# A change to a kernel

A Trainium2 kernel in Tile. Each change is traced through the code before it is run; then its result is given, and at the end why.

## The inputs

From the reference program:

~~~python
D_MODEL = 1024
BATCH = 1
SEQ = 512
DEPTH = 2
CHUNK = 64
Q_BLOCK = 128
PLE_DIM = 256
RMS_EPS = 1e-6
SB_HEADS = 8
SB_HEAD_DIM = 64
SB_WIDTH = SB_HEADS * SB_HEAD_DIM
DA_HEADS = 4
DA_HEAD_DIM = 64
DA_V_DIM = 2 * DA_HEAD_DIM
DA_QK_WIDTH = DA_HEADS * 2 * DA_HEAD_DIM
DA_WIDTH = DA_HEADS * DA_V_DIM
ROPE_THETA = 500000.0
ROPE_DIM = DA_HEAD_DIM // 4
N_GROUPS = 4
EXPERTS_PER_GROUP = 8
N_EXPERTS = N_GROUPS * EXPERTS_PER_GROUP
TOP_K = 2
EXPERT_HIDDEN = 256
MOE_BLOCK = 256
IN_SIZES = (SB_WIDTH, SB_WIDTH, SB_WIDTH, DA_QK_WIDTH, DA_QK_WIDTH, DA_WIDTH, D_MODEL, D_MODEL)
IN_WIDTH = sum(IN_SIZES)
IN_OFFSETS = tuple(int(o) for o in np.cumsum(IN_SIZES)[:-1])
DEPTH_2 = 1
HEAD_DIM = 64
SCALE = HEAD_DIM ** -0.5
NEG_INF = -1e30
EPS = 1e-6
A_GROUPS = ((128, 1), (512, 4), (2048, 16))
A_HEADS_PER_GROUP = 4
A_HEADS = A_HEADS_PER_GROUP * len(A_GROUPS)
A_WIDTH = A_HEADS * HEAD_DIM
A_OUT = A_HEADS_PER_GROUP * HEAD_DIM
LRU_WIDTH = D_MODEL // 2
LRU_C = 8.0
def setup_inputs(seed=0):
    out = dict(first_inputs(seed))
    for name, value in second_inputs(seed + 1).items():
        if name != "x":
            out[name + "_2"] = value
    return out
def setup_inputs(seed=0):
    import zlib
    import numpy as np
    out = dict(_drawn_inputs(seed))
    spreads = {}
    factors = {'b_router_group': 3.354,
     'g_ple': 14.838,
     'lru_ba_2': 42.466,
     'lru_bx_2': 8.0,
     'b_router_expert': 2.726}
    for name, (base, spread) in spreads.items():
        noise = np.random.default_rng([zlib.crc32(name.encode()), seed]).standard_normal(out[name].shape)
        drawn = base * np.exp(spread * noise) if base else spread * noise
        out[name] = jnp.asarray(drawn.astype(out[name].dtype))
    for name, factor in factors.items():
        out[name] = (out[name] * factor).astype(out[name].dtype)
    return out
~~~

## The kernel

This version passes the check below. Parts that the changes do not touch are left out, as marked.

~~~python
import math
from contextlib import ExitStack
import numpy as np
import concourse.bass as bass
import concourse.tile as tile
from concourse import mybir
from concourse.bass import ds
F32 = mybir.dt.float32
F32R = mybir.dt.float32r
BF16 = mybir.dt.bfloat16
I32 = mybir.dt.int32
AF = mybir.ActivationFunctionType
OP = mybir.AluOpType
AX = mybir.AxisListType
PSUM = bass.MemoryType.PSUM
S, D = 512, 1024
EPS = 1e-6
NEG = -1e30
MAGIC = 12582912.0
EARLY = dict(then=0, rope=-30, cut=20, norm=0, trans=0, route=0, fold=0, y=0, gather=0, hs=0, dma=0)
RAW, WHL, NWU = 4, 6, 6
LM, LH, LF = 1, 1, 3
ROPE_FREQ = (1.0, 0.1939227432012558, 0.03760603070259094, 0.007292664609849453, 0.0014142135623842478,
             0.00027424818836152554, 5.3182957344688475e-05, 1.0313385246263351e-05)
ROPE_SWAP = [(i + 8) % 16 if i < 16 else i for i in range(32)]
CONST = {}
def _const_array():
    cols = []
    pos = 0
    def put(name, a):
        nonlocal pos
        a = np.asarray(a, np.float32)
        cols.append(a)
        CONST[name] = (pos, a.shape[1])
        pos += a.shape[1]
# ... lines 36 to 42 left out
    put("iota", np.tile(np.arange(256), (128, 1)))
    put("slot", i[:, None] + 128 * np.arange(18)[None, :])
    put("down4", np.tile([4, 3, 2, 1], (128, 1)))
    put("down8", np.tile(np.arange(8, 0, -1), (128, 1)))
    put("d64", np.tile(1984 - 64 * np.arange(32), (128, 1)))
    put("e64", np.tile(64 * np.arange(32), (128, 1)))
# ... lines 49 to 59 left out
def _bucket(d):
    if d < 16:
        return max(d, 0)
    big = np.log(np.float32(d) / np.float32(16)) / np.float32(math.log(2048 / 16)) * np.float32(16)
    return min(16 + int(big), 31)
REL = {}
# ... lines 66 to 79 left out
CONST_ARRAY = _const_array()
REL_ARRAY = _rel_array()
class Kern:
    def __init__(self, ctx, tc, A, out, dbg=None, stop=None):
        self.tc, self.nc, self.A, self.out = tc, tc.nc, A, out
        self.dbg, self.stop = dbg or {}, stop
        self.n = 0
        self.const = ctx.enter_context(tc.tile_pool(name="const", bufs=1))
        self.sb = ctx.enter_context(tc.tile_pool(name="sb", bufs=1))
        self.ps = ctx.enter_context(tc.tile_pool(name="ps", bufs=1, space=PSUM))
        self.dr = ctx.enter_context(tc.tile_pool(name="dr", bufs=1, space=bass.MemoryType.DRAM))
        self.ph, self.padded = None, set()
        ctx.callback(lambda: self.ph.close())
        self.phase("mix")
    PHASES = {"mix": dict(tmp=9, g=4, f16=2, reset=1), "moe": dict(y=1, gs=2, g=5, X=2, hid=2, wu=NWU)}
    def phase(self, name):
        if self.ph is not None:
            self.ph.close()
        self.ph = ExitStack()
        self.n += 1
        self.phsb = self.ph.enter_context(self.tc.tile_pool(name=f"{name}{self.n}", bufs=1, reuse_waits="tile"))
        self.phbufs, self.phname = dict(self.PHASES[name]), name
        self.padded = {x for x in self.padded if not x[0]}
    def ring(self, tag, shape, dt, skip=0):
        if tag == "raw":
            return self.t(tag, shape, dt, bufs=RAW)
        o = skip // 4
        t = self.t(tag, [128, 1152], dt, bufs=WHL)[:, o:o + int(np.prod(shape[1:]))]
        return t if len(shape) == 2 else t.rearrange({3: "p (a b) -> p a b", 4: "p (a b c) -> p a b c"}[len(shape)],
                                                     **dict(zip("ab", shape[1:-1])))
    PADS = {("sb", "q"): 320, ("sb", "raw"): 192, ("mix", "tmp"): 64, ("mix", "f16"): 256, ("mix", "g"): 320, ("moe", "g"): 128}
    def t(self, tag, shape, dt=F32, bufs=None):
        self.n += 1
        pad = self.PADS.get((self.phname if tag in self.phbufs else "sb", tag), 0)
        if pad and (tag in self.phbufs, tag) not in self.padded:
            self.padded.add((tag in self.phbufs, tag))
            pool = self.phsb if tag in self.phbufs else self.sb
            self.nc.gpsimd.memset(pool.tile([128, pad // 4], F32, name=f"pad_{self.n}")[:, 0:1], 0.0)
        if tag in self.phbufs:
            return self.phsb.tile(shape, dt, tag=tag, name=f"{tag}_{self.n}", bufs=self.phbufs[tag])
        return self.sb.tile(shape, dt, tag=tag, name=f"{tag}_{self.n}", bufs=bufs)
    BUFS = {"q": 12, "o": 8}
    def F4(self, shape, dt=F32, tag="tmp"):
        return self.t(tag, shape, dt, bufs=self.BUFS.get(tag))
    def small(self, shape, dt=F32):
        return self.t("small", shape, dt, bufs=16)
    def pst(self, tag, shape, bufs):
        self.n += 1
        return self.ps.tile(shape, F32, tag=tag, name=f"{tag}_{self.n}", bufs=bufs)
    def mmps(self, shape):
        return self.pst("mm", shape, 2)
    def cst(self, shape, dt=F32, name=None):
        self.n += 1
        return self.const.tile(shape, dt, name=f"c_{name or ''}{self.n}")
    def consts(self):
        nc = self.nc
        keep = CONST["keep"][1]
        c = self.cst([128, keep], name="all")
        nc.sync.dma_start(c, self.A["const"][:, 0:keep])
        self.c = {k: c[:, a:a + w] for k, (a, w) in CONST.items() if a < keep}
        self.ident = self.c["ident"]
# ... lines 141 to 153 left out
        self.before = self.cst([128, 128], BF16, name="before")
        nc.vector.tensor_copy(self.before, c["before"])
        self.onesb = self.cst([128, 128], BF16, name="onesb")
        nc.vector.tensor_scalar(self.onesb, c["nones"], -1.0, None, op0=OP.mult)
    def rope_tables(self):
# ... lines 159 to 165 left out
        self.trig = self.dr.tile([128, 2, S], F32, name="trig")
# ... lines 167 to 172 left out
        for o, q, add in ((cs[:, 0], 0.0, 0.0), (cs[:, 1], 0.25, math.pi / 2)):
# ... lines 174 to 186 left out
    def copyH(self, o, i, eng, scale=1.0):
        nc = self.nc
        if eng == "act":
            nc.scalar.activation(o, i, AF.Copy, scale=scale)
        elif isinstance(scale, float) and scale == 1.0:
            nc.vector.tensor_copy(o, i)
        else:
            nc.vector.tensor_scalar(o, i, scale, None, op0=OP.mult)
    def subL(self, o, i, h, eng, scale=1.0):
        nc = self.nc
        h = h.bitcast(F32)
        e = nc.gpsimd if eng == "pool" else nc.vector
        if not (isinstance(scale, float) and scale == 1.0):
            self.nc.vector.scalar_tensor_tensor(o, i, scale, h, op0=OP.mult, op1=OP.subtract)
        else:
            e.tensor_sub(o, i, h)
    def wload(self, src, a, b, eH="act", eL="dve", skip=0):
        raw = self.ring("raw", [128, a, b], F32)
        for d, ap in src:
            self.nc.sync.dma_start(raw if d is None else raw[:, :, d], ap)
        return self.wcut(raw, a, b, eH, eL, skip)
    def early(self, what):
        return self.tc.high_priority(EARLY[what])
    def wcut(self, raw, a, b, eH="act", eL="dve", skip=0):
        h, l = (self.ring("wh", [128, a, b], F32R, skip) for _ in range(2))
        with self.early("cut"):
            self.copyH(h, raw, eH)
            self.subL(l, raw, h, eL)
        return h, l
    def wk(self, w, c0, kh):
        return [(None, w[:, c0:c0 + 256].rearrange("(p k) c -> p k c", k=8)[:, kh * 4:kh * 4 + 4])]
    def wn(self, w, c0, kh):
        return [(None, w[kh * 512:kh * 512 + 512, c0:c0 + 256].rearrange("(k p) c -> p k c", p=128))]
    def mm3(self, ps, aH, aL, bH, bL, first, last):
        mm = self.nc.tensor.matmul
        mm(ps, aH, bH, start=first, stop=False, skip_group_check=True)
        mm(ps, aH, bL, start=False, stop=False, skip_group_check=True)
        mm(ps, aL, bH, start=False, stop=last, skip_group_check=True)
    def mm3_heads(self, z, q, k, qs, n, last=True):
        for i, (x, y) in enumerate(((0, 0), (0, 1), (1, 0))):
            for m in range(2):
                r = slice(64 * m, 64 * m + 64)
                self.nc.tensor.matmul(z[:, m, :n], q[r, x, qs], k[r, y, :n], start=i == 0, stop=last and i == 2,
                                      skip_group_check=True)
    def load_x(self, src, between=()):
        xs = []
        for tt in range(4):
            x = self.F4([128, D], tag="q")
            self.nc.sync.dma_start(x, src[tt * 128:(tt + 1) * 128, :])
            xs.append(x)
            if tt < len(between):
                between[tt]()
        return xs
    def bcast(self, src, n):
        return bass.AP(tensor=src.tensor, offset=src.offset, ap=[[0, 128], [1, n]])
    def gbcast(self, g):
        t = self.F4([128, D])
        self.nc.sync.dma_start(t, self.bcast(g, D))
        return t
# ... lines 246 to 260 left out
    def squares(self, x, c, out):
        self.nc.scalar.activation(self.t("reset", [128, 256]), x[:, c * 256:c * 256 + 256], AF.Square,
                                  accum_out=out)
# ... lines 264 to 278 left out
    def scale_rows(self, h, x, r, gb):
        self.nc.vector.scalar_tensor_tensor(h.rearrange("t k p -> t p k"), x.rearrange("t (p k) -> t p k", k=8), r,
                                            gb.rearrange("t (p k) -> t p k", k=8), op0=OP.mult, op1=OP.mult)
    def stats(self, xs):
        ss = self.t("ss", [128, 4, 4], bufs=1)
        return ss, lambda c, tt: self.squares(xs[tt], c, ss[:, tt, c:c + 1])
    def two_norms(self, xs, g1, g2, dst):
# ... lines 286 to 289 left out
        hs = []
        def then(c, tt):
            cs = slice(c * 256, c * 256 + 256)
            nc.gpsimd.tensor_mul(ps[tt][:, cs], xs[tt][:, cs], b1[:, cs])
            self.squares(xs[tt], c, ss[:, tt, 0, c:c + 1])
            self.squares(ps[tt], c, ss[:, tt, 1, c:c + 1])
            if c == 3:
                s = self.small([128, 2])
                nc.vector.reduce_sum(s, ss[:, tt], axis=AX.X)
                nc.vector.scalar_tensor_tensor(s[:, 1:2], s[:, 0:1], EPS, s[:, 1:2], op0=OP.mult, op1=OP.add)
                h = self.F4([128, 8, 128])
                self.scale_rows(h, ps[tt], self.rstd(s[:, 1:2], D, eps=EPS * EPS), b2)
                hs.append(h)
                nc.scalar.activation(xs[tt], ps[tt], AF.Copy, scale=self.rstd(s[:, 0:1], D))
                nc.sync.dma_start(dst[tt * 128:tt * 128 + 128, :], xs[tt])
        return then, hs
    def transpose_h(self, h, tt, hT):
        nc = self.nc
        ps = self.pst("z", [128, 8, 128], 2)
        sl = slice(tt * 128, (tt + 1) * 128)
        with self.early("trans"):
            for i in range(8):
                nc.tensor.transpose(ps[:, i, :], h[:, i, :], self.ident)
            for half, o in enumerate(hT):
                p = ps[:, half * 4:half * 4 + 4]
                nc.scalar.activation(o[:, 0, :, sl], p, AF.Copy)
                nc.vector.tensor_sub(o[:, 1, :, sl], p, o[:, 0, :, sl].bitcast(F32))
    def new_hT(self):
        return [self.t("f16", [128, 2, 4, S], F32R) for _ in range(2)]
    def norm_T(self, xs, g, gb=None, then=None, ss=None, hs=None, lag=1):
        if hs is None:
            gb = self.gbcast(g) if gb is None else gb
# ... lines 322 to 324 left out
        for tt in range(4):
# ... lines 326 to 331 left out
        return hT
    def hk(self, hT, k, hl, sl=slice(None)):
        return hT[k // 4][:, hl, k % 4, sl]
    def proj_f(self, hT, w, c0, eL="dve"):
        ps = [self.mmps([128, S]) for _ in range(2)]
        for kh in range(2):
            wc = self.wload(self.wk(w, c0, kh), 4, 256, eL=eL)
            for mt in range(2):
                sl = slice(mt * 128, (mt + 1) * 128)
                for k in range(4):
                    self.mm3(ps[mt], wc[0][:, k, sl], wc[1][:, k, sl], hT[kh][:, 0, k], hT[kh][:, 1, k],
                             kh == 0 and k == 0, kh == 1 and k == 3)
        return ps
    def split_ps(self, o, ps, scale=1.0, eL="dve"):
        self.copyH(o[:, 0], ps, "act", scale)
        self.subL(o[:, 1], ps, o[:, 0], eL, scale)
    def tanh_half(self, o, i):
        self.last_tanh = self.nc.scalar.activation(o, i, AF.Tanh, scale=0.5)
    def after(self, ins, first):
        self.tc.add_manual_dep(ins.ins, first.ins.name, mybir.DependencyInfo(
            mybir.DependencyClass.NoSync, mybir.DependencyReason.DATA), reason="activation tables")
    def log_table(self, behind):
        self.pre = self.nc.scalar.preload_act_table_set("natural_log_exp_and_others")
        self.after(self.pre, behind)
    def dump(self, name, ap):
        if name in self.dbg:
            self.nc.sync.dma_start(self.dbg[name], ap)
    def dump_f(self, name, tiles):
        if name in self.dbg:
            for i, o in enumerate(tiles):
                t = self.F4([128, S])
                self.nc.vector.tensor_add(t, o[:, 0].bitcast(F32), o[:, 1].bitcast(F32))
                self.nc.sync.dma_start(self.dbg[name][i * 128:(i + 1) * 128], t)
    def proj_qk(self, hT, w, cols, scale, rope=False):
        nc = self.nc
        r = []
# ... lines 368 to 409 left out
    def all_of(self, f, *a):
        r = []
        for _ in f(*a, r):
            pass
        return r
    def sb_mask(self, e, n):
        e = e[:, :, n - 128:n]
        self.nc.gpsimd.affine_select(out=e, in_=e, pattern=[[0, 2], [-1, 128]],
                                     compare_op=OP.is_gt, fill=0.0, base=0, channel_multiplier=1)
    def weigh(self, po, v, vc, w):
        nk = w[0].shape[1]
        for x, y in ((0, 0), (1, 0), (0, 1)):
            for kt in range(nk):
                self.nc.tensor.matmul(po, v[kt // 2][:, x, kt % 2, vc], w[y][:, kt, :], start=x + y + kt == 0,
                                      stop=y == 1 and kt == nk - 1, skip_group_check=True)
# ... lines 425 to 506 left out
        for tt in range(4):
# ... lines 508 to 511 left out
        for tt in range(4):
# ... lines 513 to 516 left out
    def lam(self, l, lam_init):
# ... lines 518 to 530 left out
        return s[:, 0:1], g
    def add_out(self, xs, lhs, w, cfn, then=None):
        nc = self.nc
        for c in range(4):
# ... lines 535 to 545 left out
    def mix(self, l, x_src, xs, gb=None, ss=None):
# ... lines 547 to 572 left out
        def gate(c):
            g = [self.F4([128, 2, S], tag="g") for _ in range(2)]
            for i in range(2):
                for mt, ps in enumerate(self.proj_f(hT, w, 3072 + i * 1024 + c * 256)):
                    self.tanh_half(g[mt][:, i], ps)
            return g
# ... lines 579 to 609 left out
        xs = self.load_x(x_src)
        self.add_out(xs, mg, A["w_o"][l], self.wn, self.router(l, xs))
        return xs
    def router(self, l, xs):
# ... lines 614 to 628 left out
        hs = []
# ... lines 630 to 633 left out
        pz = None
        todo = []
        def turn(c, tt):
# ... lines 637 to 642 left out
            if tt == 3 or c == 3 and tt == 1:
                sl = slice(0, S) if c < 3 else slice(tt * 128 - 128, tt * 128 + 128)
                o = xT[c // 2][:, :, c % 2 * 2:c % 2 * 2 + 2, sl]
                nc.scalar.activation(o[:, 0], pz[:, :, sl], AF.Copy)
                nc.vector.tensor_sub(o[:, 1], pz[:, :, sl], o[:, 0].bitcast(F32))
                todo.append((3, lambda: logits(c, sl, o)))
        def logits(c, sl, o):
            for j in range(2):
                self.mm3(lt[:, sl], wrs[:, 0, 2 * c + j], wrs[:, 1, 2 * c + j], o[:, 0, j], o[:, 1, j],
                         c == 0 and j == 0, c == 3 and j == 1)
        def then(c, tt):
            nonlocal todo
            now = [f for n, f in todo if n == 1]
            todo = [(n - 1, f) for n, f in todo if n > 1]
            for f in now:
                f()
            todo.append((1, lambda: turn(c, tt)))
            if c == 3 and tt == 3:
                while todo:
                    todo.sort(key=lambda x: -x[0])
                    todo.pop()[1]()
            cs = slice(c * 256, c * 256 + 256)
            turned = lambda a: a.rearrange("t (p k) -> t p k", k=8)
            nc.gpsimd.tensor_mul(xg[tt][:, :, c * 32:c * 32 + 32].rearrange("t k p -> t p k"), turned(xs[tt][:, cs]),
                                 turned(gb[:, cs]))
            self.squares(xs[tt], c, ss[:, tt, c:c + 1])
            if c == 3:
                s = self.small([128, 1])
                nc.vector.reduce_sum(s, ss[:, tt], axis=AX.X)
                self.rstd(s, D, r[:, tt:tt + 1])
                hs.append([self.F4([128, 8, 128], F32R, "o") for _ in range(2)])
                if tt < 2:
                    self.copyH(hs[tt][0], xg[tt], "act", r[:, tt:tt + 1])
                    self.subL(hs[tt][1], xg[tt], hs[tt][0], "dve", r[:, tt:tt + 1])
        return then
    def moe_route(self, l, xs):
        A, nc = self.A, self.nc
        v = nc.vector
        lt, r, hs, xg = self.routed
        rel = self.rel_parts if l == 0 else None
        R = self.F4([128, 1024], tag="g")
        R2 = self.F4([128, 1024], tag="g")
        off = [0, 0]
        def cut(n, which=0):
            t = (R, R2)[which][:, off[which]:off[which] + n]
            off[which] += n
            assert off[which] <= 1024
            return t
# ... lines 691 to 695 left out
        for tt in (2, 3):
            self.after(nc.scalar.activation(hs[tt][0], xg[tt], AF.Copy, scale=r[:, tt:tt + 1]), first)
        ps = self.mmps([128, 4, 36])
        for tt in range(4):
# ... lines 700 to 711 left out
        def first_max(x, mx, n, wt, tmp, oh):
            v.tensor_tensor(tmp, x, b4(mx, n), op=OP.is_equal)
            v.tensor_mul(tmp, tmp, wt[:, None, :].to_broadcast([128, 4, n]))
            m2 = c4()
            v.reduce_max(m2, tmp, axis=AX.X)
            v.tensor_tensor(oh, tmp, b4(m2, n), op=OP.is_equal)
# ... lines 718 to 720 left out
        pr = cut(128).rearrange("p (t g e) -> p t g e", t=4, g=4)
# ... lines 722 to 730 left out
        E = cut(256, 1).rearrange("p (i t g e) -> p i t g e", i=2, t=4, g=4)
# ... lines 732 to 736 left out
        cp = self.mmps([128, 2, 4, 32])
        mm = nc.tensor.matmul
        mm(cp[:, 0], self.before, Eb, start=True, stop=False, skip_group_check=True)
        for tt in range(3):
            mm(cp[:, 0, tt + 1:], self.onesb, Eb[:, tt:tt + 1, :].to_broadcast([128, 3 - tt, 32]), start=False,
               stop=tt == 2, skip_group_check=True)
        for tt in range(4):
            mm(cp[:, 1, 0], self.onesb, Eb[:, tt], start=False, stop=tt == 3, skip_group_check=True)
        e64 = self.c["e64"]
        nb, oe, dl = cut(32, 1), self.t("oe", [128, 32], bufs=1), cut(32, 1)
        v.tensor_scalar(nb, cp[:, 1, 0], 1.0 / 64, -1.0 / 64 - 31.5 / 64, op0=OP.mult, op1=OP.add)
        v.tensor_scalar(nb, nb, MAGIC, MAGIC, op0=OP.add, op1=OP.subtract)
        v.tensor_scalar(nb, nb, 0.0, None, op0=OP.max)
        v.tensor_tensor_scan(oe, nb, nb, 0.0, op0=OP.add, op1=OP.bypass)
        it = self.t("ovt", [1, 32], I32, bufs=1)
        v.tensor_scalar(it[:, 16:17], oe[0:1, 31:32], -1.0, 0.0, op0=OP.add, op1=OP.max)
        v.tensor_sub(dl, oe, nb)
        v.scalar_tensor_tensor(dl, dl, 64.0, self.c["d64"], op0=OP.mult, op1=OP.add)
        V, W = (cut(128, 1).rearrange("p (t e) -> p t e", t=4) for _ in range(2))
        v.tensor_add(W, cp[:, 0], e64[:, None, :].to_broadcast([128, 4, 32]))
        v.scalar_tensor_tensor(V, cp[:, 0], 64.0, dl[:, None, :].to_broadcast([128, 4, 32]), op0=OP.is_ge, op1=OP.mult)
        v.tensor_add(V, V, W)
        v.tensor_mul(Ef, Ef, V[:, None].to_broadcast([128, 2, 4, 32]))
        G = self.t("gates", [128, 4, 4], bufs=1)
        v.reduce_sum(G[:, :, 2:4].rearrange("p t i -> p i t"), Ef, axis=AX.X)
        ge, gp, es = c16(), c4(), c4()
        v.tensor_sub(ge, gl, b4(gm, 4))
        nc.scalar.activation(ge, ge, AF.Exp)
        v.reduce_sum(gp, ge, axis=AX.X)
        v.reciprocal(gp, gp)
        v.tensor_sub(sel, sel, b4(m1, 8))
        v.tensor_sub(m2, m2, m1)
        nc.scalar.activation(sel, sel, AF.Exp)
        nc.scalar.activation(m2, m2, AF.Exp)
        v.reduce_sum(es, sel, axis=AX.X)
        v.reciprocal(es, es)
        v.tensor_mul(m2, m2, es)
        v.tensor_add(m1, m2, es)
# ... lines 775 to 779 left out
        GHL = self.t("ghl", [128, 4, 2, 3], F32R, bufs=1)
# ... lines 781 to 783 left out
        v.tensor_copy(d[:, :, 2], G[:, :, 2])
        v.tensor_copy(GHL[:, :, 0], d)
        last = v.tensor_sub(GHL[:, :, 1], d, GHL[:, :, 0].bitcast(F32))
        for tt in (2, 3):
            self.after(v.scalar_tensor_tensor(hs[tt][1], xg[tt], r[:, tt:tt + 1], hs[tt][0].bitcast(F32), op0=OP.mult,
                                              op1=OP.subtract), last)
        return hs, G, GHL, oe, it
    def moe(self, l, xs):
        A, nc = self.A, self.nc
        v = nc.vector
        mm = lambda *a, **k: nc.tensor.matmul(*a, **k, skip_group_check=True)
        wg, wu, wd = A["w_exp_gate"][l], A["w_exp_up"][l], A["w_exp_down"][l]
        pk = lambda w: w.rearrange("(p k) c -> p k c", k=8)
        NG = 17
        ne = lambda g: 1 if g == NG - 1 else 2
        if l == 0:
            self.rel_parts = self.rel_loads()
        IN, OUT = {}, {}
        for g, tags in ((0, ("raw", "raw", "wh", "wh")), (1, ("q",) * 4)):
            for c in range(4):
                for i in range(2):
                    t = self.F4([128, 2, 2, 256], tag="q") if tags[c] == "q" else self.ring(tags[c], [128, 2, 2, 256], F32)
                    for j, w in enumerate((wg, wu)):
                        nc.sync.dma_start(t[:, j], pk(w[2 * g + i])[:, 2 * c:2 * c + 2])
                    for k in range(2):
                        IN[g, i, 2 * c + k] = t[:, :, k]
        hs, G, GHL, oe, it = self.moe_route(l, xs)
        steps, up, dn = [], {}, {}
        for g in range(NG + 1):
            if g < NG:
                up[g] = len(steps)
                steps.append(("up", g))
            if g > 0:
                if g == NG:
                    steps.append(None)
                dn[g - 1] = len(steps)
                steps.append(("dn", g - 1))
        N = len(steps)
        extra = []
        def weights(g, i):
            if g < NG - 1:
                return wg[2 * g + i], wu[2 * g + i], wd[2 * g + i]
            if not extra:
                e = nc.values_load(it[0:1, 0:1], engines=[mybir.EngineType.SP], min_val=0, max_val=31,
                                   skip_runtime_bounds_check_because="one of the 32 experts")
                extra.extend(w[ds(e, 1)].rearrange("o a b -> (o a) b") for w in (wg, wu, wd))
            return extra
        way_in = [(g, h, i) for g in range(2, NG) for h in range(2) for i in range(ne(g))]
        way_out = [(g, k, i) for g in range(NG) for k in range(2) for i in range(ne(g))]
        out_tags = ("wh",) * 2 + ("raw",) * 4 + ("wh",) * 4
        loads, nout = {}, [0]
        def load_in():
            if way_in:
                g, h, i = way_in.pop(0)
                t = self.t("wu", [128, 2, 4, 256])
                for j, w in enumerate(weights(g, i)[:2]):
                    nc.sync.dma_start(t[:, j], pk(w)[:, 4 * h:4 * h + 4])
                for k in range(4):
                    IN[g, i, 4 * h + k] = t[:, :, k]
                loads.setdefault((up[g], 4 * h + 3), []).append(load_in)
        def load_out():
            if way_out:
                g, k, i = way_out.pop(0)
                tag = out_tags[nout[0] % 10]
                nout[0] += 1
                t = OUT[g, i, k] = self.ring(tag, [128, 1024], F32)
                nc.sync.dma_start(t, weights(g, i)[2][k * 128:k * 128 + 128])
                loads.setdefault((dn[g], 2 * k + 1), []).append(load_out)
        self.phase("moe")
        OHs, GSs, Xs, SG, Y, OHT, HID, PS = {}, {}, {}, {}, {}, {}, {}, {}
        todo = {}
        def at(s, *fs):
            todo.setdefault(max(s, 0), []).extend(fs)
        def gather_oh(u, tt):
            if tt == 0:
                pr = G[:, :, 2:4]
                if u > 0:
                    pr = self.small([128, 4, 2])
                    nc.vector.tensor_scalar(pr, G[:, :, 2:4], -256.0 * u, None, op0=OP.add)
                OHs[u] = self.F4([128, 4, 256], F32R, "g"), pr
            OH, pr = OHs[u]
            io = self.c["iota"]
            v.tensor_scalar(OH[:, tt], io, pr[:, tt, 0:1], None, op0=OP.is_equal)
            v.scalar_tensor_tensor(OH[:, tt], io, pr[:, tt, 1:2], OH[:, tt].bitcast(F32), op0=OP.is_equal, op1=OP.add)
        def gather_gates(u):
            OH = OHs[u][0]
            pg = self.pst("tp", [128, 2, 2, 3], 1)
            for p in range(2):
                for tt in range(4):
                    mm(pg[:, p], OH[:, tt, p * 128:p * 128 + 128], GHL[:, tt], start=p == 0 and tt == 0, stop=tt == 3)
            def gates():
                gs = self.small([128, 2, 4])
                v.tensor_copy(gs[:, :, 0:3], pg[:, :, 1])
                v.tensor_add(gs[:, :, 0:3], gs[:, :, 0:3], pg[:, :, 0])
                for p in range(2):
                    v.scalar_tensor_tensor(gs[:, p, 3:4], gs[:, p, 2:3], self.c["slot"][:, 2 * u + p:2 * u + p + 1],
                                           gs[:, p, 0:1], op0=OP.is_equal, op1=OP.mult)
                v.tensor_add(gs[:, :, 3], gs[:, :, 3], gs[:, :, 1])
                GSs[u] = gs[:, :, 3]
            return gates
        def gather_rows(u, kk):
            OH = OHs[u][0]
            if kk == 0:
                Xs[u] = self.t("X", [128, 8, 256])
            n = 128 * min(2, NG - 2 * u)
            pz = self.pst("z", [128, 2, 256], 2)
            for k in range(2):
                for hl in range(2):
                    for tt in range(4):
                        mm(pz[:, k, 0:n], hs[tt][hl][:, kk * 2 + k], OH[:, tt, 0:n],
                           start=k == 0 and hl == 0 and tt == 0, stop=hl == 1 and tt == 3)
            return lambda: nc.scalar.copy(Xs[u][:, kk * 2:kk * 2 + 2, 0:n], pz[:, :, 0:n])
        def back(u, p):
            n = 64 * ne(2 * u + p)
            if p == 0:
                oh = self.F4([128, 2, 512], F32R, "g")
                OHT[2 * u], OHT[2 * u + 1] = oh[:, 0], oh[:, 1]
            tp = self.pst("tp", [128, 4, 128], 1)
            for tt in range(4):
                nc.tensor.transpose(tp[0:n, tt], OHs[u][0][:, tt, p * 128:p * 128 + n].bitcast(F32), self.ident)
            return lambda: nc.scalar.copy(OHT[2 * u + p][0:n], tp[0:n].rearrange("p t s -> p (t s)"))
        def gate(g, part):
            u, p = divmod(g, 2)
            r = slice(0, 64 * ne(g))
            if part == 0:
                SG[g] = self.t("gs", [128, 256])
                self.tanh_half(SG[g][r], PS["a", g][r, 0])
            else:
                sg, pa = SG[g], PS["a", g]
                v.scalar_tensor_tensor(sg[r], sg[r], 1.0, pa[r, 0], op0=OP.add, op1=OP.mult)
                v.scalar_tensor_tensor(sg[r], sg[r], GSs[u][r, p:p + 1], pa[r, 1], op0=OP.mult, op1=OP.mult)
        def hidden(g):
            n = 64 * ne(g)
            th = self.pst("tp", [128, 2, n], 1)
            for k in range(2):
                nc.tensor.transpose(th[:, k], SG[g][0:n, k * 128:k * 128 + 128], self.ident[0:n, 0:n])
            hid = HID[g] = self.t("hid", [128, 2, n])
            return lambda: nc.scalar.copy(hid, th)
        def rows(g, x):
            n = 64 * ne(g)
            py = PS["y", g][0:n]
            if x == 0:
                Y[g] = self.F4([128, 1024], F32R, "q"), self.F4([128, 1024], F32R, "q")
                self.copyH(Y[g][0][0:n], py, "act")
            else:
                self.subL(Y[g][1][0:n], py, Y[g][0][0:n], "dve")
        def combine(gs, tt, h):
            po = self.pst("o", [128, 512], 1)
            cs = slice(h * 512, h * 512 + 512)
            for g in gs:
                n = 64 * ne(g)
                for x in range(2):
                    mm(po, OHT[g][0:n, tt * 128:tt * 128 + 128], Y[g][x][0:n, cs], start=g == gs[0] and x == 0,
                       stop=g == gs[-1] and x == 1)
            return lambda: v.tensor_add(xs[tt][:, cs], xs[tt][:, cs], po)
        def fold(ps):
            o = self.t("y", [64, ps.shape[1]])
            nc.scalar.copy(o, ps[64:128])
            return o, lambda: v.tensor_add(o, o, ps[0:64])
        def folded(key, g, ps, then):
            o, add = fold(ps)
            def rest():
                add()
                PS[key, g] = o if key == "y" else o.rearrange("p (j c) -> p j c", j=2)
                then()
            return rest
        def work(s):
# ... lines 951 to 969 left out
            else:
                py = PS["y", g] = self.pst("z", [128, 1024], 2)
                n = 2 * ne(g)
                for j in range(n):
                    for i in range(2):
                        k, q, e = (j // 2, j % 2, i) if two else (i, j, 0)
                        cs = slice(q * 512, q * 512 + 512)
                        mm(py[64 * i:64 * i + 64, cs], HID[g][:, k, 64 * e:64 * e + 64], OUT[g, e, k][:, cs],
                           start=k == 0 or not two, stop=k == 1 or not two)
                    for f in loads.pop((s, j), ()):
                        f()
                if two:
# ... lines 982 to 985 left out
        for u in range(1, 9):
            at(max(4 * u - 3, 1), lambda u=u: gather_gates(u))
        def back_rows(y):
            for j in range(7):
                for x in range(4):
                    at(min(4 * j + 6 + x, N), lambda j=j, x=x: combine((2 * j, 2 * j + 1), x, y))
        back_rows(0)
        for u in range(9):
            for x in range(4):
                if u:
                    at(max(4 * u - 4 + x, 1), lambda u=u, x=x: gather_rows(u, x))
                if x < 2 and 2 * u + x < NG:
                    at(max(4 * u - 2 + x, 1 + x), lambda u=u, x=x: back(u, x))
        back_rows(1)
        for u in range(1, 9):
            for tt in range(4):
                at(4 * u - 6 + tt // 2, lambda u=u, tt=tt: gather_oh(u, tt))
        self.moe_overflow(l, xs, hs, G, it, oe)
        for n in range(10):
            if n < 2:
                load_out()
            if n < NWU:
                load_in()
        for tt in range(4):
            gather_oh(0, tt)
        for kk in range(4):
            gather_rows(0, kk)()
        gather_gates(0)()
        self.moe_blocks(oe, it)
        for k in (3, 7):
            loads.setdefault((0, k), []).extend([load_out] * 4)
        ET = mybir.EngineType
        with self.tc.manual_schedule(engines={ET.PE, ET.Activation, ET.DVE, ET.Pool}):
            for s in range(N + 8):
                for f in todo.pop(s, ()):
                    f = f()
                    if callable(f):
                        f()
                if s < N and steps[s]:
                    work(s)
            assert not todo and not way_in and not way_out
        for t0 in (0, 2):
            po = [self.pst("z", [128, 2, 512], 2) for _ in range(2)]
            for g in range(14, NG):
                for tt in (t0, t0 + 1):
                    for h in range(2):
                        for x in range(2):
                            mm(po[tt - t0][:, h], OHT[g][0:64 * ne(g), tt * 128:tt * 128 + 128],
                               Y[g][x][0:64 * ne(g), h * 512:h * 512 + 512], start=g == 14 and x == 0, stop=g == NG - 1 and x == 1)
            for tt in (t0, t0 + 1):
                v.tensor_add(xs[tt], xs[tt], po[tt - t0].rearrange("p h c -> p (h c)"))
        self.phase("mix")
    def moe_blocks(self, oe, it):
        v = self.nc.vector
        ft = self.t("y", [1, 16, 32])
        v.tensor_tensor(ft, oe[0:1, None, :].to_broadcast([1, 16, 32]),
                        self.c["iota"][0:1, 0:16, None].to_broadcast([1, 16, 32]), op=OP.is_le)
        fe = self.small([1, 16])
        v.reduce_sum(fe, ft, axis=AX.X)
        v.tensor_scalar(it[:, 0:16], fe, 31.0, None, op0=OP.min)
    def moe_overflow(self, l, xs, hs, G, it, oe):
        A, nc = self.A, self.nc
        v = nc.vector
        mm = lambda *a, **k: nc.tensor.matmul(*a, **k, skip_group_check=True)
        ws = [A[n][l] for n in ("w_exp_gate", "w_exp_up", "w_exp_down")]
        base = self.t("ovb", [128, 1], bufs=1)
        v.memset(base, 2112.0)
        n = nc.values_load(it[0:1, 16:17], min_val=0, max_val=15,
                           skip_runtime_bounds_check_because="1024 rows make at most 16 blocks past the first")
        with self.tc.For_i(0, n) as i:
            self.moe_blocks(oe, it)
            e = nc.values_load(it[0:1, ds(i + 1, 1)], engines=[mybir.EngineType.SP], min_val=0, max_val=31,
                               skip_runtime_bounds_check_because="a block belongs to one of the 32 experts")
            wg, wu, wd = [w[ds(e, 1)].rearrange("o a b -> (o a) b") for w in ws]
            pr = self.small([128, 4, 2])
            v.tensor_scalar(pr, G[:, :, 2:4], base, None, op0=OP.subtract)
            OH = self.F4([128, 4, 64], F32R, "g")
            io = self.c["iota"][:, 0:64]
            for tt in range(4):
                v.tensor_scalar(OH[:, tt], io, pr[:, tt, 0:1], None, op0=OP.is_equal)
                v.scalar_tensor_tensor(OH[:, tt], io, pr[:, tt, 1:2], OH[:, tt].bitcast(F32), op0=OP.is_equal, op1=OP.add)
            pg = self.pst("o", [64, 4], 1)
            for tt in range(4):
                mm(pg, OH[:, tt].bitcast(F32), G[:, tt, 0:4], start=tt == 0, stop=tt == 3)
            gs = self.small([64, 4])
            v.tensor_scalar(gs[:, 0:1], pg[:, 2:3], base[0:64], None, op0=OP.subtract)
            v.tensor_tensor(gs[:, 0:1], gs[:, 0:1], self.c["slot"][0:64, 0:1], op=OP.is_equal)
            v.tensor_mul(gs[:, 1:2], pg[:, 0:1], gs[:, 0:1])
            v.tensor_scalar(gs[:, 0:1], gs[:, 0:1], 0.0, None, op0=OP.is_equal)
            v.tensor_mul(gs[:, 2:3], pg[:, 1:2], gs[:, 0:1])
            v.tensor_add(gs[:, 1:2], gs[:, 1:2], gs[:, 2:3])
            v.tensor_scalar(gs[:, 1:2], gs[:, 1:2], 0.5, None, op0=OP.mult)
            X = self.t("X", [128, 8, 64])
            pz = self.pst("z", [128, 8, 64], 2)
            for k in range(8):
                for hl in range(2):
                    for tt in range(4):
                        mm(pz[:, k], hs[tt][hl][:, k], OH[:, tt], start=k + hl + tt == 0, stop=hl == 1 and tt == 3)
            nc.scalar.copy(X, pz)
            pa = self.mmps([128, 2, 256])
            for h in range(2):
                w = self.t("wu", [128, 2, 4, 256])
                for j, a in enumerate((wg, wu)):
                    nc.sync.dma_start(w[:, j], a.rearrange("(p k) c -> p k c", k=8)[:, 4 * h:4 * h + 4])
                for k in range(4):
                    r = slice(k % 2 * 64, k % 2 * 64 + 64)
                    mm(pa[r], X[:, 4 * h + k], w[:, :, k], start=h == 0 and k < 2, stop=h == 1 and k > 1)
            gu = self.t("y", [64, 2, 256])
            nc.scalar.copy(gu, pa[64:128])
# ... lines 1095 to 1105 left out
            for k in range(2):
                w = self.t("wu", [128, 1024])
                nc.sync.dma_start(w, wd[k * 128:k * 128 + 128])
                for h in range(2):
                    cs = slice(h * 512, h * 512 + 512)
                    mm(py[64 * k:64 * k + 64, cs], hid[:, k], w[:, cs], start=True, stop=True)
            y = self.t("y", [64, 1024])
            nc.scalar.copy(y, py[64:128])
# ... lines 1114 to 1130 left out
    def ple_rows(self, l):
# ... lines 1132 to 1135 left out
        for tt in range(4):
# ... lines 1137 to 1144 left out
        for tt in range(4):
# ... lines 1146 to 1154 left out
        return pw
    def ple(self, l, xs, then=None):
        A, nc = self.A, self.nc
        hT = self.norm_T(xs, A["g_ple"][l])
# ... lines 1159 to 1174 left out
    def rel_loads(self):
        A, nc = self.A, self.nc
        rb = self.F4([128, 20])
        nc.vector.memset(rb[32:33], NEG)
        nc.sync.dma_start(rb[0:32], A["rel_bias_2"])
        oh = [self.F4([33, 1024]) for _ in range(2)]
        nr = REL_ARRAY.shape[1]
        nc.sync.dma_start(oh[0], A["rel"][:, 0:1024])
        nc.sync.dma_start(oh[1][:, 0:nr - 1024], A["rel"][:, 1024:nr])
        return rb, oh
    def rel_tables(self, rb, oh):
        nc = self.nc
        self.rel = {}
        for name, h0, nh in (("c", 12, 8), ("a0", 0, 4), ("a1", 4, 4), ("a2", 8, 4)):
# ... lines 1189 to 1198 left out
            d = self.dr.tile([nh, n + 1], F32, name=f"rel_{name}")
            nc.sync.dma_start(d[:, 0:n], b[:, 0:n])
            self.rel[name] = (d, n + 1)
    def rel_tile(self, name, h0, n, tag):
        d, pitch = self.rel[name]
        ap = d[:]
        w = self.ring("raw", [128, 2, n], F32) if tag == "raw" else self.F4([128, 2, n], tag=tag)
        self.nc.sync.dma_start(w, bass.AP(tensor=ap.tensor, offset=ap.offset + h0 * pitch,
                                          ap=[[1, 128], [pitch, 2], [1, n]]))
        return w
# ... lines 1209 to 1379 left out
    def lru(self, hT, w, between, after):
        A, nc = self.A, self.nc
        v = nc.vector
        pr = self.F4([32, 128])
# ... lines 1384 to 1388 left out
        P = self.t("lrup", [128, 8, 4], bufs=1)
# ... lines 1390 to 1485 left out
        return oB
    def hybrid(self, x_src, hs=None):
        A, nc = self.A, self.nc
        w = A["w_in_2"][0]
# ... lines 1490 to 1508 left out
        def gate(c, i):
            g = gates[c, i] = self.F4([128, 2, S], tag="g")
            for mt, ps in enumerate(self.proj_f(hT, w, 4864 + i * 1024 + c * 256, "pool")):
                self.tanh_half(g[:, mt], ps)
        oA = []
        def between(i):
            if i == 0:
                self.dilated_weights(lse)
            else:
                oA.extend(self.dilated_sum(lse, ogs))
# ... lines 1519 to 1543 left out
        xs = self.load_x(x_src)
        ss, then = self.stats(xs)
        self.add_out(xs, mg, A["w_out_2"][0], self.wn, then)
        return xs, ss
    def ffn(self, xs, ss, then):
        A, nc = self.A, self.nc
        wg, wd = A["w_gu_2"][0], A["w_down_2"][0]
# ... lines 1551 to 1565 left out
        def add(c, tt, acc):
            cs = slice(c * 256, c * 256 + 256)
            nc.vector.tensor_add(xs[tt][:, cs], xs[tt][:, cs], acc)
            then(c, tt)
# ... lines 1570 to 1590 left out
        for tt in range(4):
# ... lines 1592 to 1597 left out
    def last_norm(self, xs, g, dst):
# ... lines 1599 to 1601 left out
        ps = [self.F4([128, D], tag=tag) for tag in ("o", "o", "g", "g")]
        def then(c, tt):
            cs = slice(c * 256, c * 256 + 256)
            self.squares(xs[tt], c, ss[:, tt, c:c + 1])
            (nc.gpsimd if c < 3 else nc.vector).tensor_mul(ps[tt][:, cs], xs[tt][:, cs], gb[:, cs])
            if c == 3:
                s = self.small([128, 1])
                nc.vector.reduce_sum(s, ss[:, tt], axis=AX.X)
                r = self.rstd(s, D)
                nc.scalar.activation(ps[tt][:, 0:512], ps[tt][:, 0:512], AF.Copy, scale=r)
                nc.vector.tensor_scalar(ps[tt][:, 512:1024], ps[tt][:, 512:1024], r, None, op0=OP.mult)
                nc.sync.dma_start(dst[tt * 128:tt * 128 + 128, :], ps[tt])
        return then
def build(tc, A, out, dbg=None, stop=None):
    with ExitStack() as ctx:
        K = Kern(ctx, tc, A, out, dbg, stop)
        def dump(name, xs):
            for tt in range(4):
                K.dump(f"{name}_{tt}", xs[tt])
        def spill(name, xs):
            d = K.dr.tile([S, D], F32, name=name)
            for tt in range(4):
                K.nc.sync.dma_start(d[tt * 128:tt * 128 + 128, :], xs[tt])
            return d
        gb = []
        first = K.load_x(A["x"][0], (lambda: gb.append(K.gbcast(A["g_mix"][0])), K.consts))
        src, xs, ss = A["x"][0], first, None
        for l in range(2):
# ... lines 1630 to 1635 left out
            else:
                src = K.dr.tile([S, D], F32, name="x_2")
# ... lines 1638 to 1643 left out
        xs, ss = K.hybrid(src, hs)
        dump("y1", xs)
        K.ffn(xs, ss, K.last_norm(xs, A["g_final_2"], out))
_INS = ['x', 'p', 'positions', 'g_mix', 'w_in', 'lam_q1', 'lam_k1', 'lam_q2', 'lam_k2', 'g_subln', 'w_br_a',
# ... lines 1648 to 1651 left out
def kernel(**inputs):
# ... lines 1653 to 1658 left out
    aps = {n: nc.dram_tensor(n, a.shape, mybir.dt.from_np(a.dtype), kind="ExternalInput").ap()
           for n, a in arrays.items()}
    A = {n: aps[f"in_{n}_dram"] for n in _INS}
    A["const"], A["rel"] = aps["const_dram"], aps["rel_dram"]
    out = nc.dram_tensor("out_0_dram", (1, S, D), F32, kind="ExternalOutput").ap()
# ... lines 1664 to 1668 left out
~~~

## The check

Each version is built for the chip and then run in the instruction-level simulator with its race detector on. The run must end, and the outputs must be finite and agree with the reference within bounds. A version can fail by a data race, a semaphore race, a deadlock, NaN or inf, wrong values, a read of memory that it has not written, or a refusal by the build. The simulator fills memory that was never written with NaN and refuses most reads of bytes that still belong to an earlier tile. Tile gives a tile its slot at its first write; tiles of one tag take their slots in the order in which the code first writes them, while other ready work may be reordered; a deadlock over slots is found when the kernel is built. The race detector takes semaphore waits and drains, with what follows from them, as order. Queue order serves between TensorE's matmuls and transposes, except in the row-tile case below; on another engine it does not order a compute instruction's write after an earlier compute instruction's read, whatever the distance. It also counts as data races, when nothing orders them, two engines on one PSUM bank and 32-partition quadrant, reads included; two matmuls from different row tiles of one tiling mode into one bank and quadrant; and two Pool instructions in which different Q7 cores both read or both write the same 16 partitions, the cores being counted from each operand's start partition. A wait on an engine's compute instruction covers its earlier compute instructions. Most reads of SBUF or PSUM bytes last written under another tensor's name are refused, padding included.

## Change 1, to the kernel above

~~~diff
--- before.py
+++ after.py
@@ -675,7 +675,7 @@
                     self.copyH(hs[tt][0], xg[tt], "act", r[:, tt:tt + 1])
                     self.subL(hs[tt][1], xg[tt], hs[tt][0], "dve", r[:, tt:tt + 1])
         return then
-    def moe_route(self, l, xs):
+    def moe_route(self, l, xs, then):
         A, nc = self.A, self.nc
         v = nc.vector
         lt, r, hs, xg = self.routed
@@ -759,6 +759,8 @@
         v.tensor_mul(Ef, Ef, V[:, None].to_broadcast([128, 2, 4, 32]))
         G = self.t("gates", [128, 4, 4], bufs=1)
         v.reduce_sum(G[:, :, 2:4].rearrange("p t i -> p i t"), Ef, axis=AX.X)
+        self.positions = G
+        then()
         ge, gp, es = c16(), c4(), c4()
         v.tensor_sub(ge, gl, b4(gm, 4))
         nc.scalar.activation(ge, ge, AF.Exp)
@@ -807,7 +809,19 @@
                         nc.sync.dma_start(t[:, j], pk(w[2 * g + i])[:, 2 * c:2 * c + 2])
                     for k in range(2):
                         IN[g, i, 2 * c + k] = t[:, :, k]
-        hs, G, GHL, oe, it = self.moe_route(l, xs)
+        OHs = {}
+        def gather_oh(u, tt):
+            if tt == 0:
+                pr = self.positions[:, :, 2:4]
+                if u > 0:
+                    pr = self.small([128, 4, 2])
+                    nc.vector.tensor_scalar(pr, self.positions[:, :, 2:4], -256.0 * u, None, op0=OP.add)
+                OHs[u] = (self.F4([128, 4, 256], F32R, "q" if u == 0 else "g")), pr
+            OH, pr = OHs[u]
+            io = self.c["iota"]
+            v.tensor_scalar(OH[:, tt], io, pr[:, tt, 0:1], None, op0=OP.is_equal)
+            v.scalar_tensor_tensor(OH[:, tt], io, pr[:, tt, 1:2], OH[:, tt].bitcast(F32), op0=OP.is_equal, op1=OP.add)
+        hs, G, GHL, oe, it = self.moe_route(l, xs, lambda: [gather_oh(0, tt) for tt in range(4)])
         steps, up, dn = [], {}, {}
         for g in range(NG + 1):
             if g < NG:
@@ -850,21 +864,10 @@
                 nc.sync.dma_start(t, weights(g, i)[2][k * 128:k * 128 + 128])
                 loads.setdefault((dn[g], 2 * k + 1), []).append(load_out)
         self.phase("moe")
-        OHs, GSs, Xs, SG, Y, OHT, HID, PS = {}, {}, {}, {}, {}, {}, {}, {}
+        GSs, Xs, SG, Y, OHT, HID, PS = {}, {}, {}, {}, {}, {}, {}
         todo = {}
         def at(s, *fs):
             todo.setdefault(max(s, 0), []).extend(fs)
-        def gather_oh(u, tt):
-            if tt == 0:
-                pr = G[:, :, 2:4]
-                if u > 0:
-                    pr = self.small([128, 4, 2])
-                    nc.vector.tensor_scalar(pr, G[:, :, 2:4], -256.0 * u, None, op0=OP.add)
-                OHs[u] = self.F4([128, 4, 256], F32R, "g"), pr
-            OH, pr = OHs[u]
-            io = self.c["iota"]
-            v.tensor_scalar(OH[:, tt], io, pr[:, tt, 0:1], None, op0=OP.is_equal)
-            v.scalar_tensor_tensor(OH[:, tt], io, pr[:, tt, 1:2], OH[:, tt].bitcast(F32), op0=OP.is_equal, op1=OP.add)
         def gather_gates(u):
             OH = OHs[u][0]
             pg = self.pst("tp", [128, 2, 2, 3], 1)
@@ -888,10 +891,11 @@
             n = 128 * min(2, NG - 2 * u)
             pz = self.pst("z", [128, 2, 256], 2)
             for k in range(2):
-                for hl in range(2):
-                    for tt in range(4):
-                        mm(pz[:, k, 0:n], hs[tt][hl][:, kk * 2 + k], OH[:, tt, 0:n],
-                           start=k == 0 and hl == 0 and tt == 0, stop=hl == 1 and tt == 3)
+                for tt in range(4):
+                    mm(pz[:, k, 0:n], hs[tt][0][:, kk * 2 + k], OH[:, tt, 0:n], start=k == 0 and tt == 0, stop=False)
+            for k in range(2):
+                for tt in range(4):
+                    mm(pz[:, k, 0:n], hs[tt][1][:, kk * 2 + k], OH[:, tt, 0:n], start=False, stop=tt == 3)
             return lambda: nc.scalar.copy(Xs[u][:, kk * 2:kk * 2 + 2, 0:n], pz[:, :, 0:n])
         def back(u, p):
             n = 64 * ne(2 * u + p)
@@ -1000,17 +1004,15 @@
         for u in range(1, 9):
             for tt in range(4):
                 at(4 * u - 6 + tt // 2, lambda u=u, tt=tt: gather_oh(u, tt))
+        for kk in range(4):
+            gather_rows(0, kk)()
+        gather_gates(0)()
         self.moe_overflow(l, xs, hs, G, it, oe)
         for n in range(10):
             if n < 2:
                 load_out()
             if n < NWU:
                 load_in()
-        for tt in range(4):
-            gather_oh(0, tt)
-        for kk in range(4):
-            gather_rows(0, kk)()
-        gather_gates(0)()
         self.moe_blocks(oe, it)
         for k in (3, 7):
             loads.setdefault((0, k), []).extend([load_out] * 4)
@@ -1075,7 +1077,7 @@
             v.tensor_mul(gs[:, 2:3], pg[:, 1:2], gs[:, 0:1])
             v.tensor_add(gs[:, 1:2], gs[:, 1:2], gs[:, 2:3])
             v.tensor_scalar(gs[:, 1:2], gs[:, 1:2], 0.5, None, op0=OP.mult)
-            X = self.t("X", [128, 8, 64])
+            X = self.F4([128, 8, 64], tag="g")
             pz = self.pst("z", [128, 8, 64], 2)
             for k in range(8):
                 for hl in range(2):
~~~

### Trace

1. Hunks, in order.
- `moe_route` gains `then`. It is called after the `reduce_sum` into `G[:, :, 2:4]` (tag "gates"), and `self.positions = G` is set.
- `gather_oh` moves above the `moe_route` call. For u=0 its `OH` becomes a tag "q" tile (pool `sb`, 12 slots), [128,4,256] F32R. For u>0 it stays tag "g".
- `OHs` is dropped from the later tuple and the old `gather_oh` is removed.
- `gather_rows`: the matmuls into `pz` (tag "z", 2 slots) are reordered, all hi halves first, then all lo halves.
- `gather_rows(0, kk)` and `gather_gates(0)` move before `moe_overflow`. They touch tags "X", "z", "tp", "small".
- The overflow loop's `X` moves from tag "X" to tag "g".

2. Operands of the early `gather_oh(0, tt)`. It reads `G[:, tt, 2:3]` and `G[:, tt, 3:4]` as pointer scalars. The `reduce_sum` just before `then()` writes `G[:, :, 2:4]`. Columns 0:2 are not read here. `iota` is a [128,256] constant. `OH[:, tt]` is written by `tensor_scalar` before `scalar_tensor_tensor` reads it. All operands are in SBUF, start at partition 0 and run on DVE. Tile adds the same-engine read-after-write waits. Between the `reduce_sum` and the end of `moe_route` the only printed access to `G` is a read of `G[:, :, 2]`. Lines 775 to 779 are left out. The old u=0 gather read `G[:, :, 2:4]` after them, so a rewrite of columns 2:4 there would matter, and none is printed.

3. Size of the "q" tile. 4×256×4 = 4096 bytes per partition, equal to the [128,1024] F32 tiles of `load_x`. The tag does not grow. "q" is not in either phase's `phbufs`, so `OH` lives in `self.sb` and survives `self.phase("moe")`.

4. Slot count of "q" at the first write of `OH(0)`. Could a thirteenth tile be needed?
- `xs` from `load_x`: 4 tiles, live through `combine` and beyond.
- Group 1 preload, `(1, ("q",) * 4)`: c in 0..3, i in 0..1, 8 tiles of [128,2,2,256] F32 = 4096 bytes. They are DMA-written before `moe_route` in code order.
- 4 + 8 = 12 = `BUFS["q"]`. The count matches the constant exactly.
- `OH(0)` is written next in code order and is the thirteenth. `hs` is tag "o" and does not enter. The tag of `xg` is in left-out lines and could only add to the count.
So `OH(0)` gets a slot only when one of the twelve is released.

5. Who releases a "q" slot? The `xs` tiles are read and written by `combine` and by the final `v.tensor_add(xs[tt], xs[tt], ...)` at the end of `moe`, so none is freed early. The eight group-1 tiles are stored as `IN[1, i, 2c+k]`. Their reader is the "up" branch of `work`, which is left out (lines 951 to 969). Printed lines fix when it runs: `steps` = up0, up1, dn0, up2, ..., so `up[1] = 1`. Its printed sibling in `moe_overflow` is `mm(pa[r], X[:, 4*h+k], w[:, :, k], ...)`, a product of gathered rows with weights. `gate` maps group g to `u, p = divmod(g, 2)`, so g=1 belongs to u=0. The only gathered rows for u=0 are `Xs[0]`, written by `nc.scalar.copy(Xs[u][...], pz[...])`, and no printed line reads `Xs`. Its consumer is therefore that branch.

6. The cycle. `pz` for u=0 comes from `mm(pz[:, k, 0:n], hs[tt][0][...], OH[:, tt, 0:n])`, which reads `OH(0)`. The chain is:
- the first write of `OH(0)` waits for a free "q" slot;
- a slot frees when up1 has read an `IN[1, ...]` tile, or when an `xs` tile ends;
- up1 needs `Xs[0]`, which needs `pz`, which needs `OH(0)`;
- `xs` ends after `combine((0, 1), ...)`, which needs `OHT[0]` from `back(0, 0)`, a transpose of `OHs[0][0]`.
A second route holds without the data argument. `gather_rows(0, kk)` and the overflow `For_i` stand in code before `work(1)`. The order rule for a tag puts the eight preloads ahead of `OH(0)`, so they take their slots before it. In the passing code the next "q" tile after the preloads is `Y[0]` in `rows`, after dn0 (step 2) and so after up1 has freed eight slots. The change puts a "q" write ahead of that release. No schedule breaks the cycle, and a deadlock over slots is found at build.

7. Reordered `gather_rows`. `pz` is [128,2,256] F32 = 2048 bytes, one bank, with k=0 in columns 0:256 and k=1 in 256:512. Only the matmul k=0, tt=0, hi has `start=True`. The Trainium skill, page "PSUM — Partial Sum Buffer", states that this clears the written bits of the whole bank on the quadrants written, and that a later matmul without the flag overwrites where the bit is clear. The output spans 128 partitions, so all four quadrants are cleared. k=1, tt=0, hi overwrites its columns, and the other fifteen minus one matmuls add. Corrected count: 16 matmuls, 2 overwrite, 14 add. For u=8, n = 128×min(2, 17−16) = 128, with disjoint columns 0:128 and 256:384. The sums equal the old ones.

8. "X" slots around the loop. `Xs[0]` is now written before `moe_overflow` and lives across it. The loop's `X` left tag "X", so "X" (2 slots) holds `Xs[0]` alone until `Xs[1]`. This closes.

9. "g" slots in the loop. `OH` [128,4,64], `X` [128,8,64] = 2048 bytes, below the 4096 of a "g" slot. Five slots exist and, with `OH(0)` gone from "g", none is held on entry. Lines 1095 to 1130 are left out and may take more. `X` is fully written by `nc.scalar.copy(X, pz)` before `mm(pa[r], X[:, 4*h+k], ...)` reads it.

10. "small" ring. `GSs[0]` is a "small" tile (16 slots) now held across the loop, which takes `fe`, `pr`, `gs` per trip. Three printed tiles plus one held leave ample room. The "tp" tile `pg` is read by `gates()` at once and freed before the loop.

11. Weighing. Steps 2, 3 and 7 to 10 close. Steps 4 to 6 show thirteen "q" tiles wanted against twelve slots, with every release depending on `OH(0)`. This holds on every schedule and is met while the first layer's `moe` is scheduled, before any simulation. The forecast is a deadlock over "q" slots found at build.

Verdict before the run: it deadlocks (chance of passing: 5 in 100).

### Result

The version deadlocked.

~~~text
DeadlockException: Deadlock detected!
Tile ovb_1909_11866 (needed by I-11867, InstMemset from kernel.py::1054) is waiting for a slot of tag 'ovb' of pool 'sb' (bufs=1); all of that tag's slots are held by ovb_701_4414.
Tile raw_746_4668 (needed by I-4669, InstDMACopy from kernel.py::864) is waiting for a slot of tag 'raw' of pool 'sb' (bufs=4); all of that tag's slots are held by raw_656_4149, raw_657_4152, raw_658_4155, raw_659_4158.
Tile q_691_4288 (needed by I-4289, InstTensorScalarPtr from kernel.py::822) is waiting for a slot of tag 'q' of pool 'sb' (bufs=12); all of that tag's slots are held by q_555_3464, q_556_3466, q_557_3468, q_558_3470, q_664_4173, q_665_4176, q_666_4179, q_667_4182, q_668_4185, q_669_4188, q_670_4191, q_671_4194.
Tile wh_750_4684 (needed by I-4685, InstDMACopy from kernel.py::864) is waiting for a slot of tag 'wh' of pool 'sb' (bufs=6); all of that tag's slots are held by wh_660_4161, wh_661_4164, wh_662_4167, wh_663_4170, wh_733_4619, wh_735_4624.
Tile o_1166_7012 (needed by I-7013, InstDMACopy from kernel.py::1136) is waiting for a slot of tag 'o' of pool 'sb' (bufs=8); all of that tag's slots are held by o_629_3976, o_630_3977, o_637_4024, o_638_4025, o_644_4073, o_645_4074, o_651_4140, o_652_4141.
If the tiles on a line above must be live at the same time, raise bufs= for their tag or give some of them another tag.
  line 1666, in kernel: with tile.TileContext(nc) as tc:
~~~

## Trying a fix

Steps 4 to 6 found it: q_691_4288 is `OH(0)`, q_555 to q_558 are `xs`, q_664 to q_671 the group-1 preloads. `OH(0)` needs a slot outliving the phase whose release never waits for it; "wh" has two spare then.

~~~diff
--- before.py
+++ after.py
@@ -817,5 +817,5 @@
                     pr = self.small([128, 4, 2])
                     nc.vector.tensor_scalar(pr, self.positions[:, :, 2:4], -256.0 * u, None, op0=OP.add)
-                OHs[u] = (self.F4([128, 4, 256], F32R, "q" if u == 0 else "g")), pr
+                OHs[u] = (self.F4([128, 4, 256], F32R, "g") if u else self.ring("wh", [128, 4, 256], F32R)), pr
             OH, pr = OHs[u]
             io = self.c["iota"]
~~~

Group 0 holds four of six "wh" slots, so `OH(0)` takes the fifth without growing the pool. The first `load_out` takes the sixth; the second waits for up0, which needs `OH(0)` and preloaded weights, not that load. A later "wh" load that needs the slot of `OH(0)` waits for `back(0, 1)` at step 2, also independent of it. The risk is a load coded before its slot's release, or left-out users of "wh"; a pass is likelier than not. Chance of passing: 77 in 100.

The patched version passed the check.

The run confirms the patched version on the check; it was not run on a chip. The patch cures the fault and keeps the early gather. It gives up one early load: the second `load_out` now waits for a "wh" slot until a group-0 preload is read. That up0 does this rests on the left-out branch of `work`. A thirteenth "q" slot was another place; its space was not tried.

## Why change 1 failed

The rule that decides the case is Tile's: a tile takes its slot at its first write, in code order within its tag, and a slot frees only after its holder's last use. Before the change `OH` for u=0 was a "g" tile of the "moe" phase, and the next "q" tile stood behind the reads of the preloads.

On a chip. The build stops while the instructions are being ordered, so no program exists and nothing reaches a chip.

The trace in hindsight. The forecast was right. Step 4 decided it with its count, and step 6 closed the cycle through the data. The second route in step 6 is weaker than it says: code order binds tiles of one tag, and other ready work may be reordered, so the data chain carries the verdict. Step 5 rested on the left-out "up" branch of `work`; steps 2 and 9 rested on left-out parts of `moe_route` and `moe_overflow`. Step 9 is wrong to call all of lines 1095 to 1130 left out: lines 1106 to 1113 are printed, and they take tiles of "wu" and "y", none of "g". The message settles the doubt on `xg`: it is not among the "q" holders. The patched version keeps the early `then()`, the reordered `gather_rows` and the "g" `X`, so steps 2, 7, 8, 9 and 10 met no fault in that build and run; whether the overflow loop of step 9 made a trip in the simulator is not shown. The trace named no second fault, and the run showed none.

To carry over. When a change moves a tile to another tag or moves its first write earlier, count that tag's tiles already written and not yet released at that point against `bufs`, and, if no slot is free, check whether at least one holder can be released without waiting, directly or through other work, for the new tile.
